# A change to a kernel

A Trainium2 kernel in Tile. Each change is traced through the code before it is run; then its result is given, and at the end why.

## The inputs

From the reference program:

~~~python
D_MODEL = 1024
BATCH = 1
SEQ = 256
DEPTH = 2
N_MIXERS = 2
N_A = (DEPTH + 1) // 2
N_B = DEPTH // 2
SSM_EXPAND = 2
D_INNER = SSM_EXPAND * D_MODEL
SSM_HEAD_DIM = 64
SSM_HEADS = D_INNER // SSM_HEAD_DIM
SSM_GROUPS = 8
SSM_HPG = SSM_HEADS // SSM_GROUPS
SSM_STATE = 128
CONV_K = 4
CONV_DIM = D_INNER + 2 * SSM_GROUPS * SSM_STATE
SSM_IN_DIM = D_INNER + CONV_DIM + SSM_HEADS
NORM_GROUP = D_INNER // SSM_GROUPS
CHUNK = 128
DT_MIN = 0.001
DT_MAX = 0.1
MLA_HEADS = 16
Q_LORA = 384
KV_LORA = 256
QK_NOPE = 64
QK_ROPE = 32
V_DIM = 64
QK_DIM = QK_NOPE + QK_ROPE
MLA_IN_DIM = Q_LORA + KV_LORA + QK_ROPE
ROPE_THETA = 10000.0
Q_BLOCK = 128
D_FF = 2816
EPS = 1e-6
kernel_name = "hybrid_ssd_mla_macaron_trunk"
~~~

The reference program's inputs, by name, type and shape:

~~~text
x: float32 [1, 256, 1024]
positions: int32 [1, 256]
norm_w: float32 [2, 3, 1024]
ffn_w_gate: float32 [2, 2, 1024, 2816]
ffn_w_up: float32 [2, 2, 1024, 2816]
ffn_w_down: float32 [2, 2, 2816, 1024]
ssm_w_in: float32 [1, 1024, 6176]
ssm_conv_w: float32 [1, 4, 4096]
ssm_conv_b: float32 [1, 4096]
ssm_dt_bias: float32 [1, 32]
ssm_a_log: float32 [1, 32]
ssm_d: float32 [1, 32]
ssm_norm_w: float32 [1, 2048]
ssm_w_out: float32 [1, 2048, 1024]
mla_w_in: float32 [1, 1024, 672]
mla_q_a_norm: float32 [1, 384]
mla_kv_a_norm: float32 [1, 256]
mla_w_q_b: float32 [1, 384, 1536]
mla_w_kv_b: float32 [1, 256, 2048]
mla_q_norm: float32 [1, 96]
mla_k_norm: float32 [1, 96]
mla_w_out: float32 [1, 1024, 1024]
~~~

## The kernel

This version passes the check below. Parts that the changes do not touch are left out, as marked.

~~~python
import math
from contextlib import ExitStack
import numpy as np
import concourse.bass as bass
import concourse.tile as tile
from concourse import mybir
from concourse._compat import with_exitstack
F32 = mybir.dt.float32
F32R = mybir.dt.float32r
BF16 = mybir.dt.bfloat16
I32 = mybir.dt.int32
AF = mybir.ActivationFunctionType
ALU = mybir.AluOpType
AX = mybir.AxisListType
PSUM = bass.MemoryType.PSUM
P = 128
T = 256
NB = T // P
D = 1024
KD = D // P
FF = 2816
KF = FF // P
DI = 2048
HD = 64
NH = 32
NG = 8
KC = 4
EPS = 1e-6
QL, KVL, NOPE, ROPE, VD, MH = 384, 256, 64, 32, 64, 16
QK = NOPE + ROPE
UNIT = 8
NARROW = 32
THETA = 10000.0
AHEAD = 4
S_NW, S_CW, S_CB, S_DS, S_SN, S_QA, S_KA = 0, 48, 176, 208, 224, 240, 243
S_DTB, S_AL, S_QN, S_KN, S_QC, S_KC, S_END = 245, 309, 373, 469, 565, 566, 567
C_ID, C_U, C_SL, C_CM, C_NEG, C_I2, C_IF, C_END = 0, 128, 256, 384, 768, 896, 928, 944
def unit_sizes():
    def cut(n):
        return [UNIT] * (n // UNIT) + ([n % UNIT] if n % UNIT else [])
    ffn = [4] * 2 + cut(KF * KD * 2 - 8) + cut(KD * KF)
    narrow = [KD * NARROW // P]
    ssm = narrow + cut(KD * 48) + cut(16 * KD)
    mla = cut(KD * 5) + narrow + ([6, 3] * 2 + [8] * 2) * 2 + cut(64)
    before = ffn + ssm + ffn + ffn
    return before + mla + ffn, len(ffn), len(before)
SIZES, SSM0, MLA0 = unit_sizes()
POOL_UNITS = [SSM0 + n for n in (26, 34, 42)] + [MLA0 + n for n in (15, *range(17, 26))]
EARLY = (MLA0 + 10, MLA0 + 16)
class Stream:
    def __init__(self, nc, wpool, src):
        self.nc, self.pool, self.src = nc, wpool, src
        self.sizes = SIZES
        self.offs = [0]
        for n in self.sizes:
            self.offs.append(self.offs[-1] + n * P * P)
        self.raw, self.parts = {}, {}
        self.loaded = self.split = 0
        self.unit, self.pos = 0, 0
    def load(self, upto):
        while self.loaded < min(upto, len(self.sizes)):
            u = self.loaded
            if u in EARLY:
                self.loaded += 1
                continue
            n = self.sizes[u]
            t = self.pool.tile([P, UNIT * P], F32, tag="raw", name="raw", bufs=AHEAD)
            self.nc.sync.dma_start(
                t[:, : n * P],
                self.src[self.offs[u] : self.offs[u + 1]].rearrange("(p c) -> p c", p=P),
            )
            self.raw[u] = t
            self.loaded += 1
    def cut(self, upto):
        while self.split < min(upto, len(self.sizes)):
            u = self.split
            if u in EARLY:
                self.split += 1
                continue
            n = self.sizes[u] * P
            self.load(u + 1)
            raw = self.raw.pop(u)
            self.split += 1
            if self.sizes[u] == KD * NARROW // P:
                t = self.pool.tile([P, UNIT * P], F32R, tag="whi", name="whi", bufs=4)
                t = t[:, : 2 * n].rearrange("p (k a c) -> p k a c", a=2, c=NARROW)
                src = raw[:, :n].rearrange("p (k c) -> p k c", c=NARROW)
                self.nc.scalar.copy(t[:, :, 0], src)
                self.nc.vector.tensor_tensor(
                    out=t[:, :, 1], in0=src, in1=t[:, :, 0].bitcast(F32), op=ALU.subtract
                )
                self.parts[u] = t
                continue
            hi = self.pool.tile([P, UNIT * P], F32R, tag="whi", name="whi", bufs=4)
            lo = self.pool.tile([P, UNIT * P], F32R, tag="wlo", name="wlo", bufs=4)
            self.nc.scalar.copy(hi[:, :n], raw[:, :n])
            eng = self.nc.gpsimd if u in POOL_UNITS else self.nc.vector
            eng.tensor_tensor(
                out=lo[:, :n], in0=raw[:, :n], in1=hi[:, :n].bitcast(F32), op=ALU.subtract
            )
            self.parts[u] = (hi, lo)
    def early(self, pool, u):
        n = self.sizes[u] * P
        raw = self.pool.tile([P, UNIT * P], F32, tag="raw", name="raw", bufs=AHEAD)
# ... lines 105 to 107 left out
        hi = pool.tile([P, n], F32R, name=f"hi{u}", bufs=1)
        lo = pool.tile([P, n], F32R, name=f"lo{u}", bufs=1)
        self.nc.scalar.copy(hi, raw[:, :n])
        self.nc.gpsimd.tensor_tensor(
            out=lo, in0=raw[:, :n], in1=hi.bitcast(F32), op=ALU.subtract
        )
        self.parts[u] = (hi, lo)
    def ahead(self):
        self.load(self.unit + AHEAD)
        self.cut(self.unit + 3)
    def narrow(self):
        assert self.pos == 0
        self.ahead()
        self.unit += 1
        return self.parts.pop(self.unit - 1)
    def next(self, n=1):
        if self.pos == 0:
            self.ahead()
        hi, lo = self.parts[self.unit]
        s = slice(self.pos * P, (self.pos + n) * P)
        self.pos += n
        assert self.pos <= self.sizes[self.unit]
        if self.pos == self.sizes[self.unit]:
            self.parts.pop(self.unit)
            self.unit, self.pos = self.unit + 1, 0
        return hi[:, s], lo[:, s]
@with_exitstack
def trunk(ctx: ExitStack, tc: tile.TileContext, xt, pos, wts, small, consts, out):
    nc = tc.nc
    cp = ctx.enter_context(tc.tile_pool(name="cp", bufs=1))
    wp = ctx.enter_context(tc.tile_pool(name="wp", bufs=4))
    sp = ctx.enter_context(tc.tile_pool(name="sp", bufs=2))
    dp = ctx.enter_context(tc.tile_pool(name="dp", bufs=1, space=bass.MemoryType.DRAM))
    psa = ctx.enter_context(tc.tile_pool(name="psa", bufs=4, space=PSUM))
    psm = ctx.enter_context(tc.tile_pool(name="psm", bufs=4, space=PSUM))
    sm = cp.tile([P, S_END], F32, name="sm")
    cst = cp.tile([P, C_END], F32, name="cst")
    x = cp.tile([P, KD, T], F32, name="x")
    xp = cp.tile([P, KD, 2, T], F32R, name="xp")
    xh, xl = xp[:, :, 0], xp[:, :, 1]
    ones = cp.tile([P, 1], F32, name="ones")
    nc.gpsimd.memset(ones, 1.0)
    used = cp.tile([P, 1], F32, name="used")
    nc.scalar.copy(used, ones)
    nw = cp.tile([P, KD], F32, name="nw")
    nc.sync.dma_start(nw, small[:, S_NW : S_NW + KD])
    ws = Stream(nc, wp, wts)
# ... lines 155 to 160 left out
    mhalf = cp.tile([P, 32], F32, name="mhalf")
    nc.gpsimd.memset(mhalf, -0.5)
    def acc_ps():
        return psa.tile([P, 2 * T], F32, tag="acc", name="acc")
    def misc_ps():
        return psm.tile([P, 2 * T], F32, tag="misc", name="misc")
    def mm3(o, w, h, l, start, stop):
        nc.tensor.matmul(o, w[0], h, start=start, stop=False)
        nc.tensor.matmul(o, w[0], l, start=False, stop=False)
        nc.tensor.matmul(o, w[1], h, start=False, stop=stop)
    def mm2(o, w, hl, start, stop):
        ops = [
            (o, w[0], hl.rearrange("p a t -> p (a t)")),
            (o[:, :T], w[1], hl[:, 0]),
        ]
        for i, (dst, a, b) in enumerate(ops if start else ops[::-1]):
            nc.tensor.matmul(dst, a, b, start=start and i == 0, stop=stop and i == 1)
    def mm_narrow(o, w, k):
        both = w[:, k].rearrange("p a c -> p (a c)")
        nc.tensor.matmul(o[: 2 * NARROW], both, xh[:, k], start=k == 0, stop=False)
        nc.tensor.matmul(o[: 2 * NARROW], both, xl[:, k], start=False, stop=k == KD - 1)
    def mm3t(o, h, l, w, start, stop):
        nc.tensor.matmul(o, h, w[0], start=start, stop=False)
        nc.tensor.matmul(o, l, w[0], start=False, stop=False)
        nc.tensor.matmul(o, h, w[1], start=False, stop=stop)
    def two_part(hi, lo, src):
        nc.scalar.copy(hi, src)
        nc.vector.tensor_tensor(out=lo, in0=src, in1=hi.bitcast(F32), op=ALU.subtract)
    def scaled_parts(hi, lo, src, w):
        nc.scalar.activation(hi, src, AF.Copy, scale=w)
        nc.vector.scalar_tensor_tensor(
            out=lo, in0=src, scalar=w, in1=hi.bitcast(F32), op0=ALU.mult, op1=ALU.subtract
        )
    def add_square(acc, src, first):
        if first:
            nc.gpsimd.tensor_tensor(out=acc, in0=src, in1=src, op=ALU.mult)
            return
        sq = sp.tile([P, T], F32, tag="sq", name="sq")
        nc.gpsimd.tensor_tensor(out=sq, in0=src, in1=src, op=ALU.mult)
        nc.gpsimd.tensor_tensor(out=acc, in0=acc, in1=sq, op=ALU.add)
    def rs_col(acc, n):
        ps = misc_ps()
# ... lines 203 to 206 left out
        v = sp.tile([P, NB], F32, tag="rsv", name="rsv")
# ... lines 208 to 210 left out
        r = sp.tile([P, NB], F32, tag="rsc", name="rsc", bufs=4)
        nc.gpsimd.tensor_tensor(out=r, in0=v, in1=mhalf[:, :NB], op=ALU.pow)
        return r
    def spread(r):
        ps = misc_ps()
        for b in range(NB):
            nc.tensor.transpose(
                ps[:, b * P : (b + 1) * P], r[:, b : b + 1].broadcast_to([P, P]), ident
            )
        return ps
    tabled = []
    def in_turn(ins):
        if tabled:
            tc.add_manual_dep(
                ins.ins, tabled[-1].ins.name,
                mybir.DependencyInfo(
                    mybir.DependencyClass.NoSync, mybir.DependencyReason.DATA
                ),
                reason="order of tables",
            )
        tabled.append(ins)
    accs = {}
    def use_x(n, d):
        if n is None:
            nc.sync.dma_start(out[:, d], x[:, d])
            return
        w = sm[:, S_NW + n * KD + d : S_NW + n * KD + d + 1] if n else nw[:, d : d + 1]
        scaled_parts(xh[:, d], xl[:, d], x[:, d], w)
        if d == 0:
            accs[n] = sp.tile([P, T], F32, tag="xsq", name="xsq")
        add_square(accs[n], x[:, d], d == 0)
    def make_rs(n, half=False):
        ps = spread(rs_col(accs.pop(n), D))
        rs = sp.tile([P, T], F32, tag="rs", name="rs")
        nc.vector.tensor_copy(rs, ps[:, :T])
        if not half:
            return rs, None
        rh = sp.tile([P, T], F32, tag="rh", name="rh", bufs=1)
        nc.scalar.mul(rh, ps[:, :T], 0.5)
        return rs, rh
    def pair(ap, n=2):
        return ap.unsqueeze(1).broadcast_to([P, n, T])
    def wide(ap):
        return ap.rearrange("p (a t) -> p a t", t=T)
    def ffn(n, nxt, early=()):
        early = list(early)
        with tc.tile_pool(name="fp", bufs=2) as fp:
            ap = fp.tile([P, KF, 2, T], F32R, name="ap", bufs=1)
            def both(ps, tag):
                t = fp.tile([P, T], F32, tag=tag, name=tag)
                nc.scalar.copy(t, ps[:, T:])
                nc.vector.tensor_tensor(out=t, in0=ps[:, :T], in1=t, op=ALU.add)
                return t
            def gated(q, pg, pu):
                g = both(pg, "g")
                u = both(pu, "u")
                nc.vector.tensor_tensor(out=g, in0=g, in1=rs, op=ALU.mult)
                s = fp.tile([P, T], F32, tag="s", name="s")
                in_turn(nc.scalar.activation(s, g, AF.Silu))
                nc.vector.tensor_tensor(out=u, in0=u, in1=s, op=ALU.mult)
                two_part(ap[:, q, 0], ap[:, q, 1], u)
            ps = [misc_ps(), acc_ps(), misc_ps(), acc_ps()]
            for k in range(KD):
                for o in ps:
                    mm2(o, ws.next(), xp[:, k], k == 0, k == KD - 1)
            rs, rh = make_rs(n, True)
            for j in range(2):
                gated(j, ps[2 * j], ps[2 * j + 1])
            for q in range(2, KF):
                pg, pu = misc_ps(), acc_ps()
                for k in range(KD):
                    mm2(pg, ws.next(), xp[:, k], k == 0, k == KD - 1)
                    mm2(pu, ws.next(), xp[:, k], k == 0, k == KD - 1)
                gated(q, pg, pu)
                if early and q % 2 == 0:
                    ws.early(*early.pop(0))
            assert not early
            for d in range(KD):
                ps = acc_ps()
                y = fp.tile([P, T], F32, tag="y", name="y")
                if d < KD - 1:
                    for k in range(KF):
                        mm2(ps, ws.next(), ap[:, k], k == 0, k == KF - 1)
                    nc.scalar.copy(y, ps[:, T:])
                    nc.vector.tensor_tensor(out=y, in0=ps[:, :T], in1=y, op=ALU.add)
                    nc.vector.tensor_tensor(out=y, in0=y, in1=rh, op=ALU.mult)
                else:
                    for k in range(KF):
                        mm3(ps[:, :T], ws.next(), ap[:, k, 0], ap[:, k, 1], k == 0, k == KF - 1)
                    nc.vector.tensor_tensor(out=y, in0=ps[:, :T], in1=rh, op=ALU.mult)
                nc.vector.tensor_tensor(out=x[:, d], in0=x[:, d], in1=y, op=ALU.add)
                use_x(nxt, d)
    def project_out(nk, hl, nxt):
        for d in range(KD):
            ps = acc_ps()
            if d < KD - 1:
                for k in range(nk):
                    mm2(ps, ws.next(), hl[:, k], k == 0, k == nk - 1)
                nc.vector.tensor_tensor(out=x[:, d], in0=x[:, d], in1=ps[:, T:], op=ALU.add)
            else:
                for k in range(nk):
                    mm3(ps[:, :T], ws.next(), hl[:, k, 0], hl[:, k, 1], k == 0, k == nk - 1)
            nc.vector.tensor_tensor(out=x[:, d], in0=x[:, d], in1=ps[:, :T], op=ALU.add)
            use_x(nxt, d)
    def ssm(n, nxt):
        with tc.tile_pool(name="mp", bufs=2) as mp:
            U = cst[:, C_U : C_U + P]
            SL = cst[:, C_SL : C_SL + P]
            yp = mp.tile([P, 16, 2, T], F32R, name="yp", bufs=1)
            yh, yl = yp[:, :, 0], yp[:, :, 1]
            bt = mp.tile([P, NG, T], F32, name="bt", bufs=1)
            ct = mp.tile([P, NG, T], F32, name="ct", bufs=1)
            ups = [mp.tile([P, 2, KC - 1 + T], F32, name=f"up{i}", bufs=1) for i in range(2)]
            for u in ups:
                nc.gpsimd.memset(u[:, :, : KC - 1], 0.0)
            count = [0]
            def proj(o):
                for k in range(KD):
                    mm3(o, ws.next(), xh[:, k], xl[:, k], k == 0, k == KD - 1)
            def conv(ps, tile0, dst):
                up = ups[count[0] % 2]
                count[0] += 1
                nc.vector.tensor_tensor(
                    out=up[:, :, KC - 1 :], in0=wide(ps), in1=pair(rs), op=ALU.mult
                )
                a = mp.tile([P, 2, T], F32, tag="ca", name="ca")
                for j in range(2):
                    t = tile0 + j
                    w = [sm[:, S_CW + t * KC + k : S_CW + t * KC + k + 1] for k in range(KC)]
                    nc.scalar.activation(
                        a[:, j], up[:, j, 0:T], AF.Identity,
                        bias=sm[:, S_CB + t : S_CB + t + 1], scale=w[0],
                    )
                    b = mp.tile([P, T], F32, tag="cb", name="cb")
                    nc.scalar.activation(b, up[:, j, 1 : 1 + T], AF.Copy, scale=w[1])
                    nc.gpsimd.tensor_tensor(out=a[:, j], in0=a[:, j], in1=b, op=ALU.add)
                    nc.gpsimd.tensor_tensor(
                        out=b, in0=up[:, j, 2 : 2 + T], in1=w[2].broadcast_to([P, T]), op=ALU.mult
                    )
                    nc.gpsimd.tensor_tensor(out=a[:, j], in0=a[:, j], in1=b, op=ALU.add)
                    nc.vector.scalar_tensor_tensor(
                        out=a[:, j], in0=up[:, j, 3 : 3 + T], scalar=w[3], in1=a[:, j],
                        op0=ALU.mult, op1=ALU.add,
                    )
                in_turn(nc.scalar.activation(dst, a, AF.Silu))
            pd, pb = acc_ps(), acc_ps()
            wd = ws.narrow()
            for k in range(KD):
                mm_narrow(pd[:, :T], wd, k)
                mm3(pb[:, :T], ws.next(), xh[:, k], xl[:, k], k == 0, k == KD - 1)
            rs, _ = make_rs(n)
            proj(pb[:, T:])
            dtr = mp.tile([2 * NH, T], F32, tag="row", name="dtr", bufs=1)
            nc.vector.tensor_tensor(
                out=dtr, in0=pd[: 2 * NH, :T], in1=rs[: 2 * NH], op=ALU.mult
            )
            conv(pb, 16, bt[:, 0:2])
            def small_tile(name, w=2 * NH):
                return mp.tile([P, w], F32, name=name, bufs=1)
            ps = misc_ps()
            for b in range(NB):
                nc.tensor.transpose(
                    ps[:, b * 2 * NH : (b + 1) * 2 * NH], dtr[:, b * P : (b + 1) * P],
                    ident[: 2 * NH, : 2 * NH],
                )
            halves = ps[:, : 4 * NH].rearrange("p (b a h) -> p a b h", b=NB, a=2)
            v = small_tile("dtv")
            v2 = v.rearrange("p (b h) -> p b h", b=NB)
            bias = sm[:, S_DTB : S_DTB + 2 * NH].rearrange("p (b h) -> p b h", b=NB)
            nc.vector.tensor_tensor(out=v2, in0=halves[:, 0], in1=bias, op=ALU.add)
            nc.vector.tensor_tensor(out=v2, in0=v2, in1=halves[:, 1], op=ALU.add)
            e = small_tile("dte")
            nc.vector.scalar_tensor_tensor(
                out=e, in0=v, scalar=-1.0, in1=v, op0=ALU.mult, op1=ALU.max
# ... lines 385 to 394 left out
            nc.vector.tensor_tensor(out=z2, in0=z, in1=z, op=ALU.mult)
            po = small_tile("dtp")
            nc.vector.tensor_scalar_mul(po, z2, 1.0 / 17.0)
            for c in (15, 13, 11, 9, 7, 5, 3):
# ... lines 399 to 403 left out
            )
            dt = small_tile("dt")
            nc.vector.tensor_scalar_max(v, v, 0.0)
            nc.vector.scalar_tensor_tensor(
                out=dt, in0=po, scalar=2.0, in1=v, op0=ALU.mult, op1=ALU.add
            )
            dta = small_tile("dta")
            nc.vector.scalar_tensor_tensor(
                out=dta, in0=dt, scalar=-1.0, in1=am, op0=ALU.mult, op1=ALU.mult
            )
            pb = acc_ps()
            proj(pb[:, :T])
            proj(pb[:, T:])
            conv(pb, 18, bt[:, 2:4])
            ps = misc_ps()
            nc.tensor.matmul(ps[:, : 2 * NH], U, dta, start=True, stop=True)
            nc.tensor.matmul(ps[:, 2 * NH : 3 * NH], SL, dta[:, :NH], start=True, stop=True)
            bias = small_tile("bias", 3 * NH)
            nc.vector.tensor_scalar_mul(bias[:, : 2 * NH], ps[:, : 2 * NH], -1.0)
            nc.vector.tensor_copy(bias[:, 2 * NH :], ps[:, 2 * NH : 3 * NH])
            ps = misc_ps()
            for b in range(NB):
                nc.tensor.matmul(
                    ps[:NH, b * P : (b + 1) * P], dta[:, b * NH : (b + 1) * NH], U,
                    start=True, stop=True,
                )
            ac = mp.tile([NH, T], F32, tag="row", name="ac", bufs=1)
            nc.scalar.copy(ac, ps[:NH, :T])
            acd = dp.tile([NH, T], F32, name="acd")
            nc.sync.dma_start(acd, ac)
            for i in range(2, 8):
                pb = acc_ps()
                proj(pb[:, :T])
                proj(pb[:, T:])
                dst = bt if i < 4 else ct
                conv(pb, 16 + 2 * i, dst[:, (2 * i) % 8 : (2 * i) % 8 + 2])
            st = {}
            def stage_a(g):
                ps = misc_ps()
                nc.tensor.matmul(ps[:, :T], bt[:, g, :P], ct[:, g], start=True, stop=True)
                nc.tensor.matmul(
                    ps[:, T : T + P], bt[:, g, P:], ct[:, g, P:], start=True, stop=True
                )
                cb = mp.tile([P, 3 * P], F32, tag="cbm", name="cbm")
                nc.vector.tensor_tensor(
                    out=cb, in0=ps[:, : 3 * P], in1=cst[:, C_CM : C_CM + 3 * P], op=ALU.mult
                )
                acb = mp.tile([P, 4, T], F32, tag="acb", name="acb")
                nc.sync.dma_start(
                    acb, acd[4 * g : 4 * g + 4].unsqueeze(0).broadcast_to([P, 4, T])
                )
                ms = []
                for hp in range(2):
                    dec = mp.tile([P, 2, 3 * P], F32, tag="dec", name="dec", bufs=8)
                    for j in range(2):
                        h = 4 * g + 2 * hp + j
                        for o, i, b in ((0, 0, h), (1, 1, 2 * NH + h), (2, 1, NH + h)):
                            nc.vector.tensor_scalar(
                                out=dec[:, j, o * P : (o + 1) * P],
                                in0=acb[:, 2 * hp + j, i * P : (i + 1) * P],
                                scalar1=bias[:, b : b + 1], scalar2=0.0,
                                op0=ALU.add, op1=ALU.min,
                            )
                    in_turn(nc.scalar.activation(dec, dec, AF.Exp))
                    (nc.gpsimd if hp else nc.vector).tensor_tensor(
                        out=dec, in0=dec, in1=cb.unsqueeze(1).broadcast_to([P, 2, 3 * P]),
                        op=ALU.mult,
                    )
                    ms.append(dec)
                st[g, "m"] = ms
            def stage_t(g):
                xs = st[g, "x"]
                ps = misc_ps()
                for b in range(NB):
                    for j in range(2):
                        nc.tensor.transpose(
                            ps[:, (2 * b + j) * P : (2 * b + j + 1) * P],
                            xs[:, j, b * P : (b + 1) * P], ident,
                        )
                xd = mp.tile([P, NB, 4, HD], F32, tag="xd", name="xd")
                nc.vector.tensor_tensor(
                    out=xd, in0=ps.rearrange("p (b h c) -> p b h c", b=NB, h=4),
                    in1=dt.rearrange("p (b h) -> p b h", b=NB)[:, :, 4 * g : 4 * g + 4]
                    .unsqueeze(3).broadcast_to([P, NB, 4, HD]),
                    op=ALU.mult,
                )
                st[g, "xd"] = xd
            def stage_y(g):
                xs, zs, xd, ms = (st.pop((g, k)) for k in ("x", "z", "xd", "m"))
                ps = misc_ps()
                for hp in range(2):
                    for j in range(2):
                        o = ps[j * HD : (j + 1) * HD, hp * T : (hp + 1) * T]
                        nc.tensor.matmul(
                            o, xd[:, 0, 2 * hp + j], ms[hp][:, j, :T], start=True, stop=False
                        )
                        nc.tensor.matmul(
                            o[:, P:], xd[:, 1, 2 * hp + j], ms[hp][:, j, T:],
                            start=False, stop=True,
                        )
                y = mp.tile([P, 2, T], F32, tag="tmp", name="y", bufs=3)
                for j in range(2):
                    t = 2 * g + j
                    nc.vector.scalar_tensor_tensor(
                        out=y[:, j], in0=xs[:, j], scalar=sm[:, S_DS + t : S_DS + t + 1],
                        in1=ps[:, j * T : (j + 1) * T], op0=ALU.mult, op1=ALU.add,
                    )
                gt = mp.tile([P, 2, T], F32, tag="gt", name="gt")
                nc.gpsimd.tensor_tensor(out=gt, in0=y, in1=zs, op=ALU.mult)
                sq = sp.tile([P, T], F32, tag="xsq", name="gsq")
                for j in range(2):
                    add_square(sq, gt[:, j], j == 0)
                st[g, "g"], st[g, "q"] = gt, sq
            def stage_n(g):
                st[g, "r"] = rs_col(st.pop((g, "q")), 2 * P)
            def stage_o(g):
                gt = st.pop((g, "g"))
                ps = spread(st.pop((g, "r")))
                gn = mp.tile([P, 2, T], F32, tag="tmp", name="gn", bufs=3)
                for j in range(2):
                    t = 2 * g + j
                    nc.vector.scalar_tensor_tensor(
                        out=gn[:, j], in0=gt[:, j], scalar=sm[:, S_SN + t : S_SN + t + 1],
                        in1=ps[:, :T], op0=ALU.mult, op1=ALU.mult,
                    )
                two_part(yh[:, 2 * g : 2 * g + 2], yl[:, 2 * g : 2 * g + 2], gn)
            for g in range(NG):
                px = acc_ps()
                proj(px[:, :T])
                proj(px[:, T:])
                xs = mp.tile([P, 2, T], F32, tag="xs", name="xs", bufs=3)
                conv(px, 2 * g, xs)
                st[g, "x"] = xs
                if g:
                    stage_y(g - 1)
                if g > 1:
                    stage_o(g - 2)
                pz = acc_ps()
                proj(pz[:, :T])
                proj(pz[:, T:])
                zt = mp.tile([P, 2, T], F32, tag="tmp", name="zt", bufs=3)
                nc.vector.tensor_tensor(out=zt, in0=wide(pz), in1=pair(rs), op=ALU.mult)
                zs = mp.tile([P, 2, T], F32, tag="zs", name="zs")
                in_turn(nc.scalar.activation(zs, zt, AF.Silu))
                st[g, "z"] = zs
                if g % 2 == 0:
                    stage_a(g)
                    stage_a(g + 1)
                stage_t(g)
                if g:
                    stage_n(g - 1)
            stage_y(NG - 1)
            stage_o(NG - 2)
            stage_n(NG - 1)
            stage_o(NG - 1)
            project_out(16, yp, nxt)
    def angles():
        pi_ = cp.tile([P, NB], I32, name="pi_")
        nc.gpsimd.dma_start(pi_, pos)
        pt = cp.tile([P, NB], F32, name="pt")
        nc.vector.tensor_copy(pt, pi_)
        ang = cp.tile([P, NB, 16], F32, name="ang")
        for b in range(NB):
            nc.vector.tensor_scalar_mul(ang[:, b], cst[:, C_IF : C_IF + 16], pt[:, b : b + 1])
        tn = cp.tile([P, NB, 16], F32, name="tn")
        big = 1.5 * 2.0**23
        nc.vector.tensor_scalar(
            out=tn, in0=ang, scalar1=1.0 / (2 * math.pi), scalar2=big,
            op0=ALU.mult, op1=ALU.add,
        )
        nc.vector.tensor_scalar_add(tn, tn, -big)
        c1 = 6.28125
        c2 = float(np.float32(np.round((2 * math.pi - c1) * 2**21) / 2**21))
        c3 = 2 * math.pi - c1 - c2
        for c in (c1, c2, c3):
            nc.vector.scalar_tensor_tensor(
                out=ang, in0=tn, scalar=-c, in1=ang, op0=ALU.mult, op1=ALU.add
            )
        lim = float(np.nextafter(np.float32(math.pi), np.float32(0)))
        nc.vector.tensor_scalar(
            out=ang, in0=ang, scalar1=lim, scalar2=-lim, op0=ALU.min, op1=ALU.max
        )
        sn = cp.tile([P, NB, 16], F32, name="sn")
        cs = cp.tile([P, NB, 16], F32, name="cs")
        nc.scalar.activation(sn, ang, AF.Sin)
        nc.scalar.activation(cs, ang, AF.Sin, scale=0.5)
        nc.vector.scalar_tensor_tensor(
            out=cs, in0=cs, scalar=-2.0, in1=cs, op0=ALU.mult, op1=ALU.mult
        )
        nc.vector.tensor_scalar_add(cs, cs, 1.0)
        def gained(name, w):
            out = []
            for j, (tab, o) in enumerate(((cs, 0), (sn, 16), (cs, 16), (sn, 0))):
                t = cp.tile([P, NB, 16], F32, name=f"{name}{j}")
                nc.gpsimd.tensor_tensor(
                    out=t, in0=tab, in1=w[:, o : o + 16].unsqueeze(1).broadcast_to([P, NB, 16]),
                    op=ALU.mult,
                )
                out.append(t)
            return out
        return (
            gained("qtab", sm[:, S_QN + NOPE : S_QN + QK]),
            gained("ktab", sm[:, S_KN + NOPE : S_KN + QK]),
        )
    def mla(n, nxt):
        with tc.tile_pool(name="lp", bufs=2) as lp:
            def one(name, shape, dt=F32):
                return lp.tile(shape, dt, name=name, bufs=1)
# ... lines 612 to 629 left out
            def latent(i, ps):
                lat = lp.tile([P, T], F32, tag="lat", name="lat", bufs=3)
                nc.vector.tensor_tensor(out=lat, in0=ps, in1=rs, op=ALU.mult)
                c = S_QA + i if i < 3 else S_KA + i - 3
                scaled_parts(lh[:, i], ll[:, i], lat, sm[:, c : c + 1])
                key = "q" if i < 3 else "kv"
                if i in (0, 3):
                    accs[key] = sp.tile([P, T], F32, tag="xsq", name="xsq")
                add_square(accs[key], lat, i in (0, 3))
            def proj():
                ps = acc_ps()
                for k in range(KD):
                    mm3(ps[:, :T], ws.next(), xh[:, k], xl[:, k], k == 0, k == KD - 1)
                return ps
# ... lines 644 to 684 left out
            def rope(dst, src, nh, tabs):
                a, b = src[:, :, :, :16], src[:, :, :, 16:]
                ts = []
                for j, (part, tab) in enumerate(zip((a, b, b, a), tabs)):
                    t = lp.tile([P, NB, nh, 16], F32, tag=f"ro{j}_{nh}", name="ro", bufs=1)
# ... lines 690 to 699 left out
            def half(i):
                ss = one(f"ss{i}", [P, NB, 3, 8])
                for c in (2 * i, 2 * i + 1):
                    w = [ws.next(3) for _ in range(3)]
                    h0 = 4 * (c % 2)
                    for b in range(NB):
# ... lines 706 to 715 left out
                        sq = lp.tile([P, 4, QK], F32, tag="qsq", name="qsq")
# ... lines 717 to 724 left out
                for b in range(NB):
# ... lines 726 to 732 left out
                    sq = lp.tile([P, 8, NOPE], F32, tag="ksq", name="ksq")
# ... lines 734 to 756 left out
                rope(a, a, 8, qtab)
            def to_heads(dst, src, h0, w=None):
                ps = misc_ps()
                for h in range(2):
# ... lines 761 to 793 left out
            def scores(h, qT, kT):
# ... lines 795 to 802 left out
                mx = lp.tile([P, NB], F32, tag="mx", name="mx", bufs=4)
                sums = lp.tile([P, NB], F32, tag="sums", name="sums", bufs=4)
                pr = lp.tile([P, 3 * P], F32, tag="pr", name="pr", bufs=4)
# ... lines 806 to 817 left out
            def turned(pr):
                ps = misc_ps()
                for i in range(3):
                    c = slice(i * P, (i + 1) * P)
                    nc.tensor.transpose(ps[:, c], pr[:, c], ident)
                pT = lp.tile([P, 3 * P], F32, tag="pT", name="pT", bufs=4)
                nc.vector.tensor_copy(pT, ps[:, : 3 * P])
                return pT
# ... lines 826 to 838 left out
            def out_half(i, d):
                ps = acc_ps()
                for k in range(4):
                    j = 4 * i + k
                    mm3(ps[:, :T], ws.next(), oh[:, j], ol[:, j], k == 0, k == 3)
                nc.vector.tensor_tensor(out=x[:, d], in0=x[:, d], in1=ps[:, :T], op=ALU.add)
                if i == 1:
                    use_x(nxt, d)
            qTs, prs, pTs = {}, {}, {}
            def turn_heads(h):
                kT = lp.tile([QK, 2, T], F32, tag="kT", name="kT", bufs=2)
                to_heads(kT, kc, h, wc)
                qT = lp.tile([QK, 2, T], F32, tag="qT", name="qT", bufs=2)
                to_heads(qT, qc, h)
                qTs[h // 2] = qT, kT
# ... lines 854 to 867 left out
    ps = misc_ps()
# ... lines 869 to 878 left out
    for i, (f, n) in enumerate(plan):
        nxt = n + 1 if i + 1 < len(plan) else None
        if i == 3:
            ep = early.enter_context(tc.tile_pool(name="ep", bufs=1))
# ... lines 883 to 888 left out
def tiles_of(w):
    k, m = w.shape
    return w.reshape(k // P, P, m // P, P).transpose(0, 2, 1, 3)
def packed_weights(a):
    seq = []
    def add(ts):
        seq.append(np.ascontiguousarray(ts.reshape(-1, P, P)))
    def ffn(i, j):
        g, u = tiles_of(a["ffn_w_gate"][i, j]), tiles_of(a["ffn_w_up"][i, j])
        gu = np.stack([g, u])
        add(gu[:, :, :2].transpose(1, 2, 0, 3, 4))
        add(gu[:, :, 2:].transpose(2, 1, 0, 3, 4))
        add(tiles_of(a["ffn_w_down"][i, j]).transpose(1, 0, 2, 3))
    def by_column(w):
        add(tiles_of(w).transpose(1, 0, 2, 3))
    def by_pair(w0, w1):
        add(np.stack([tiles_of(w0)[:, 0], tiles_of(w1)[:, 0]], 1))
    def narrow(w):
        w = w.reshape(KD, P, NARROW).transpose(1, 0, 2).reshape(P, KD * NARROW)
        add(w.reshape(P, -1, P).transpose(1, 0, 2))
    ffn(0, 0)
    w = a["ssm_w_in"][0]
    wz, wx, wb, wc, wd = np.split(w, [DI, 2 * DI, 2 * DI + 1024, 2 * DI + 2048], axis=1)
    narrow(wd)
    by_column(wb)
    by_column(wc)
    for g in range(NG):
        by_column(wx[:, 256 * g : 256 * g + 256])
        by_column(wz[:, 256 * g : 256 * g + 256])
    by_column(a["ssm_w_out"][0])
    ffn(0, 1)
    ffn(1, 0)
    w = a["mla_w_in"][0]
    wq, wkv, wr = np.split(w, [QL, QL + KVL], axis=1)
    by_pair(wq[:, :P], wq[:, P : 2 * P])
    by_column(wq[:, 2 * P :])
    by_column(wkv)
    narrow(wr)
    kv = a["mla_w_kv_b"][0].reshape(KVL, MH, NOPE + VD)
    wk, wv = (
        tiles_of(np.ascontiguousarray(part).reshape(KVL, MH * 64))
        for part in (kv[:, :, :NOPE], kv[:, :, NOPE:])
    )
    wq = tiles_of(a["mla_w_q_b"][0])
    for i in range(2):
        for t, n, c in ((wq, 3, 2 * i), (wq, 3, 2 * i + 1), (wk, 4, i), (wv, 4, i)):
            add(t[:, n * c : n * c + n])
    by_column(a["mla_w_out"][0][:512])
    by_column(a["mla_w_out"][0][512:])
    ffn(1, 1)
    tiles = np.concatenate(seq)
# ... lines 940 to 948 left out
def packed_small(a):
    def cols(v):
        return v.reshape(-1, P).T
    def rows(v):
        return np.broadcast_to(v.reshape(1, -1), (P, v.size))
    def headed(v):
        return np.concatenate([v, v[: P - v.size]]).reshape(P, 1)
    conv = a["ssm_conv_w"][0].reshape(KC, 32, P).transpose(2, 1, 0).reshape(P, 32 * KC)
    parts = [
        cols(a["norm_w"].reshape(-1)), conv, cols(a["ssm_conv_b"][0]),
        cols(np.repeat(a["ssm_d"][0], HD)), cols(a["ssm_norm_w"][0]),
        cols(a["mla_q_a_norm"][0]), cols(a["mla_kv_a_norm"][0]),
        rows(np.tile(a["ssm_dt_bias"][0], 2)), rows(np.tile(a["ssm_a_log"][0], 2)),
        rows(a["mla_q_norm"][0]), rows(a["mla_k_norm"][0]),
        headed(a["mla_q_norm"][0]), headed(a["mla_k_norm"][0]),
    ]
    out = np.ascontiguousarray(np.concatenate(parts, axis=1))
    assert out.shape == (P, S_END)
    return out
def constants():
    i = np.arange(P)
    upper = (i[:, None] <= i[None, :]).astype(np.float32)
    out = np.zeros((P, C_END), np.float32)
    out[:, C_ID : C_ID + P] = np.eye(P)
    out[:, C_U : C_U + P] = upper
    out[:, C_SL : C_SL + P] = (i[:, None] > i[None, :]).astype(np.float32)
    out[:, C_CM : C_CM + 3 * P] = np.concatenate([upper, np.ones((P, P)), upper], axis=1)
    out[:, C_NEG : C_NEG + P] = np.where(i[None, :] > i[:, None], -1e30, 0.0)
    out[:64, C_I2 : C_I2 + NH] = (i[:64, None] % NH == i[None, :NH])
    inv = 1.0 / (THETA ** (np.arange(0, ROPE, 2, dtype=np.float32) / np.float32(ROPE)))
    out[:, C_IF : C_IF + 16] = inv.astype(np.float32)[None]
    return out
def kernel(**inputs):
    import concourse.bacc as bacc
    from concourse.bass_utils import run_bass_kernel_spmd
    a = {k: np.asarray(v) for k, v in inputs.items()}
    xt = np.ascontiguousarray(a["x"][0].T.reshape(KD, P, T).transpose(1, 0, 2))
    arrays = {
        "xt": xt,
        "pos": np.ascontiguousarray(a["positions"][0].reshape(NB, P).T),
        "wts": packed_weights(a),
        "small": packed_small(a),
        "consts": constants(),
    }
    nc = bacc.Bacc("TRN2", target_bir_lowering=False, num_devices=1)
    args = [
        nc.dram_tensor(n, v.shape, mybir.dt.from_np(v.dtype), kind="ExternalInput").ap()
        for n, v in arrays.items()
    ]
    args.append(nc.dram_tensor("out", (P, KD, T), F32, kind="ExternalOutput").ap())
# ... lines 999 to 1004 left out
~~~

## The check

Each version is built for the chip and then run in the instruction-level simulator with its race detector on. The run must end, and the outputs must be finite and agree with the reference within bounds. A version can fail by a data race, a semaphore race, a deadlock, NaN or inf, wrong values, a read of memory that it has not written, or a refusal by the build. The simulator fills memory that was never written with NaN and refuses most reads of bytes that still belong to an earlier tile. Tile gives a tile its slot at its first write; tiles of one tag take their slots in the order in which the code first writes them, while other ready work may be reordered; a deadlock over slots is found when the kernel is built.

## Change 1, to the kernel above

~~~diff
--- before.py
+++ after.py
@@ -31,7 +31,7 @@
 UNIT = 8
 NARROW = 32
 THETA = 10000.0
-AHEAD = 4
+AHEAD, SPLIT = 4, 5
 S_NW, S_CW, S_CB, S_DS, S_SN, S_QA, S_KA = 0, 48, 176, 208, 224, 240, 243
 S_DTB, S_AL, S_QN, S_KN, S_QC, S_KC, S_END = 245, 309, 373, 469, 565, 566, 567
 C_ID, C_U, C_SL, C_CM, C_NEG, C_I2, C_IF, C_END = 0, 128, 256, 384, 768, 896, 928, 944
@@ -40,12 +40,12 @@
         return [UNIT] * (n // UNIT) + ([n % UNIT] if n % UNIT else [])
     ffn = [4] * 2 + cut(KF * KD * 2 - 8) + cut(KD * KF)
     narrow = [KD * NARROW // P]
-    ssm = narrow + cut(KD * 48) + cut(16 * KD)
+    ssm = narrow + [UNIT] * 64
     mla = cut(KD * 5) + narrow + ([6, 3] * 2 + [8] * 2) * 2 + cut(64)
     before = ffn + ssm + ffn + ffn
     return before + mla + ffn, len(ffn), len(before)
 SIZES, SSM0, MLA0 = unit_sizes()
-POOL_UNITS = [SSM0 + n for n in (26, 34, 42)] + [MLA0 + n for n in (15, *range(17, 26))]
+POOL_UNITS = [MLA0 + n for n in (15, *range(17, 26))]
 EARLY = (MLA0 + 10, MLA0 + 16)
 class Stream:
     def __init__(self, nc, wpool, src):
@@ -82,7 +82,7 @@
             raw = self.raw.pop(u)
             self.split += 1
             if self.sizes[u] == KD * NARROW // P:
-                t = self.pool.tile([P, UNIT * P], F32R, tag="whi", name="whi", bufs=4)
+                t = self.pool.tile([P, UNIT * P], F32R, tag="whi", name="whi", bufs=SPLIT)
                 t = t[:, : 2 * n].rearrange("p (k a c) -> p k a c", a=2, c=NARROW)
                 src = raw[:, :n].rearrange("p (k c) -> p k c", c=NARROW)
                 self.nc.scalar.copy(t[:, :, 0], src)
@@ -91,8 +91,8 @@
                 )
                 self.parts[u] = t
                 continue
-            hi = self.pool.tile([P, UNIT * P], F32R, tag="whi", name="whi", bufs=4)
-            lo = self.pool.tile([P, UNIT * P], F32R, tag="wlo", name="wlo", bufs=4)
+            hi = self.pool.tile([P, UNIT * P], F32R, tag="whi", name="whi", bufs=SPLIT)
+            lo = self.pool.tile([P, UNIT * P], F32R, tag="wlo", name="wlo", bufs=SPLIT)
             self.nc.scalar.copy(hi[:, :n], raw[:, :n])
             eng = self.nc.gpsimd if u in POOL_UNITS else self.nc.vector
             eng.tensor_tensor(
@@ -113,8 +113,8 @@
         )
         self.parts[u] = (hi, lo)
     def ahead(self):
-        self.load(self.unit + AHEAD)
-        self.cut(self.unit + 3)
+        self.load(self.unit + SPLIT)
+        self.cut(self.unit + SPLIT - 1)
     def narrow(self):
         assert self.pos == 0
         self.ahead()
@@ -300,26 +300,9 @@
                     nc.vector.tensor_tensor(out=y, in0=ps[:, :T], in1=rh, op=ALU.mult)
                 nc.vector.tensor_tensor(out=x[:, d], in0=x[:, d], in1=y, op=ALU.add)
                 use_x(nxt, d)
-    def project_out(nk, hl, nxt):
-        for d in range(KD):
-            ps = acc_ps()
-            if d < KD - 1:
-                for k in range(nk):
-                    mm2(ps, ws.next(), hl[:, k], k == 0, k == nk - 1)
-                nc.vector.tensor_tensor(out=x[:, d], in0=x[:, d], in1=ps[:, T:], op=ALU.add)
-            else:
-                for k in range(nk):
-                    mm3(ps[:, :T], ws.next(), hl[:, k, 0], hl[:, k, 1], k == 0, k == nk - 1)
-            nc.vector.tensor_tensor(out=x[:, d], in0=x[:, d], in1=ps[:, :T], op=ALU.add)
-            use_x(nxt, d)
     def ssm(n, nxt):
         with tc.tile_pool(name="mp", bufs=2) as mp:
             U = cst[:, C_U : C_U + P]
-            SL = cst[:, C_SL : C_SL + P]
-            yp = mp.tile([P, 16, 2, T], F32R, name="yp", bufs=1)
-            yh, yl = yp[:, :, 0], yp[:, :, 1]
-            bt = mp.tile([P, NG, T], F32, name="bt", bufs=1)
-            ct = mp.tile([P, NG, T], F32, name="ct", bufs=1)
             ups = [mp.tile([P, 2, KC - 1 + T], F32, name=f"up{i}", bufs=1) for i in range(2)]
             for u in ups:
                 nc.gpsimd.memset(u[:, :, : KC - 1], 0.0)
@@ -327,44 +310,50 @@
             def proj(o):
                 for k in range(KD):
                     mm3(o, ws.next(), xh[:, k], xl[:, k], k == 0, k == KD - 1)
-            def conv(ps, tile0, dst):
+            def conv(ps, tiles, dst):
                 up = ups[count[0] % 2]
                 count[0] += 1
                 nc.vector.tensor_tensor(
                     out=up[:, :, KC - 1 :], in0=wide(ps), in1=pair(rs), op=ALU.mult
                 )
                 a = mp.tile([P, 2, T], F32, tag="ca", name="ca")
-                for j in range(2):
-                    t = tile0 + j
-                    w = [sm[:, S_CW + t * KC + k : S_CW + t * KC + k + 1] for k in range(KC)]
+                b = mp.tile([P, 2, T], F32, tag="cb", name="cb")
+                def w(t, k):
+                    return sm[:, S_CW + t * KC + k : S_CW + t * KC + k + 1]
+                for j, t in enumerate(tiles):
                     nc.scalar.activation(
                         a[:, j], up[:, j, 0:T], AF.Identity,
-                        bias=sm[:, S_CB + t : S_CB + t + 1], scale=w[0],
+                        bias=sm[:, S_CB + t : S_CB + t + 1], scale=w(t, 0),
                     )
-                    b = mp.tile([P, T], F32, tag="cb", name="cb")
-                    nc.scalar.activation(b, up[:, j, 1 : 1 + T], AF.Copy, scale=w[1])
-                    nc.gpsimd.tensor_tensor(out=a[:, j], in0=a[:, j], in1=b, op=ALU.add)
-                    nc.gpsimd.tensor_tensor(
-                        out=b, in0=up[:, j, 2 : 2 + T], in1=w[2].broadcast_to([P, T]), op=ALU.mult
-                    )
-                    nc.gpsimd.tensor_tensor(out=a[:, j], in0=a[:, j], in1=b, op=ALU.add)
-                    nc.vector.scalar_tensor_tensor(
-                        out=a[:, j], in0=up[:, j, 3 : 3 + T], scalar=w[3], in1=a[:, j],
-                        op0=ALU.mult, op1=ALU.add,
-                    )
+                    nc.scalar.activation(b[:, j], up[:, j, 1 : 1 + T], AF.Copy, scale=w(t, 1))
+                nc.gpsimd.tensor_tensor(out=a, in0=a, in1=b, op=ALU.add)
+                for k in (2, 3):
+                    for j, t in enumerate(tiles):
+                        nc.vector.scalar_tensor_tensor(
+                            out=a[:, j], in0=up[:, j, k : k + T], scalar=w(t, k), in1=a[:, j],
+                            op0=ALU.mult, op1=ALU.add,
+                        )
                 in_turn(nc.scalar.activation(dst, a, AF.Silu))
-            pd, pb = acc_ps(), acc_ps()
+            st = {}
+            def stage_bc(g, pb=None):
+                if pb is None:
+                    pb = misc_ps()
+                    proj(pb[:, :T])
+                proj(pb[:, T:])
+                bc = mp.tile([P, 2, T], F32, tag="bc", name="bc", bufs=4)
+                conv(pb, (16 + g, 24 + g), bc)
+                st[g, "bc"] = bc
+            pd, pb = misc_ps(), misc_ps()
             wd = ws.narrow()
             for k in range(KD):
                 mm_narrow(pd[:, :T], wd, k)
                 mm3(pb[:, :T], ws.next(), xh[:, k], xl[:, k], k == 0, k == KD - 1)
             rs, _ = make_rs(n)
-            proj(pb[:, T:])
             dtr = mp.tile([2 * NH, T], F32, tag="row", name="dtr", bufs=1)
             nc.vector.tensor_tensor(
                 out=dtr, in0=pd[: 2 * NH, :T], in1=rs[: 2 * NH], op=ALU.mult
             )
-            conv(pb, 16, bt[:, 0:2])
+            stage_bc(0, pb)
             def small_tile(name, w=2 * NH):
                 return mp.tile([P, w], F32, name=name, bufs=1)
             ps = misc_ps()
@@ -411,38 +400,27 @@
             nc.vector.scalar_tensor_tensor(
                 out=dta, in0=dt, scalar=-1.0, in1=am, op0=ALU.mult, op1=ALU.mult
             )
-            pb = acc_ps()
-            proj(pb[:, :T])
-            proj(pb[:, T:])
-            conv(pb, 18, bt[:, 2:4])
+            stage_bc(1)
             ps = misc_ps()
-            nc.tensor.matmul(ps[:, : 2 * NH], U, dta, start=True, stop=True)
-            nc.tensor.matmul(ps[:, 2 * NH : 3 * NH], SL, dta[:, :NH], start=True, stop=True)
-            bias = small_tile("bias", 3 * NH)
-            nc.vector.tensor_scalar_mul(bias[:, : 2 * NH], ps[:, : 2 * NH], -1.0)
-            nc.vector.tensor_copy(bias[:, 2 * NH :], ps[:, 2 * NH : 3 * NH])
+            ones_p = ones.broadcast_to([P, P])
+            nc.tensor.matmul(ps[:, : 2 * NH], U, dta, start=True, stop=False)
+            nc.tensor.matmul(ps[:, NH : 2 * NH], ones_p, dta[:, :NH], start=False, stop=True)
+            bias = small_tile("bias")
+            nc.vector.tensor_scalar_mul(bias, ps[:, : 2 * NH], -1.0)
             ps = misc_ps()
-            for b in range(NB):
-                nc.tensor.matmul(
-                    ps[:NH, b * P : (b + 1) * P], dta[:, b * NH : (b + 1) * NH], U,
-                    start=True, stop=True,
-                )
+            nc.tensor.matmul(ps[:NH, :P], dta[:, :NH], U, start=True, stop=True)
+            nc.tensor.matmul(ps[:NH, P:T], dta[:, NH:], U, start=True, stop=False)
+            nc.tensor.matmul(ps[:NH, P:T], dta[:, :NH], ones_p, start=False, stop=True)
             ac = mp.tile([NH, T], F32, tag="row", name="ac", bufs=1)
             nc.scalar.copy(ac, ps[:NH, :T])
             acd = dp.tile([NH, T], F32, name="acd")
             nc.sync.dma_start(acd, ac)
-            for i in range(2, 8):
-                pb = acc_ps()
-                proj(pb[:, :T])
-                proj(pb[:, T:])
-                dst = bt if i < 4 else ct
-                conv(pb, 16 + 2 * i, dst[:, (2 * i) % 8 : (2 * i) % 8 + 2])
-            st = {}
             def stage_a(g):
+                bc = st.pop((g, "bc"))
                 ps = misc_ps()
-                nc.tensor.matmul(ps[:, :T], bt[:, g, :P], ct[:, g], start=True, stop=True)
+                nc.tensor.matmul(ps[:, :T], bc[:, 0, :P], bc[:, 1], start=True, stop=True)
                 nc.tensor.matmul(
-                    ps[:, T : T + P], bt[:, g, P:], ct[:, g, P:], start=True, stop=True
+                    ps[:, T : T + P], bc[:, 0, P:], bc[:, 1, P:], start=True, stop=True
                 )
                 cb = mp.tile([P, 3 * P], F32, tag="cbm", name="cbm")
                 nc.vector.tensor_tensor(
@@ -457,17 +435,17 @@
                     dec = mp.tile([P, 2, 3 * P], F32, tag="dec", name="dec", bufs=8)
                     for j in range(2):
                         h = 4 * g + 2 * hp + j
-                        for o, i, b in ((0, 0, h), (1, 1, 2 * NH + h), (2, 1, NH + h)):
-                            nc.vector.tensor_scalar(
-                                out=dec[:, j, o * P : (o + 1) * P],
-                                in0=acb[:, 2 * hp + j, i * P : (i + 1) * P],
-                                scalar1=bias[:, b : b + 1], scalar2=0.0,
-                                op0=ALU.add, op1=ALU.min,
-                            )
-                    in_turn(nc.scalar.activation(dec, dec, AF.Exp))
-                    (nc.gpsimd if hp else nc.vector).tensor_tensor(
-                        out=dec, in0=dec, in1=cb.unsqueeze(1).broadcast_to([P, 2, 3 * P]),
-                        op=ALU.mult,
+                        row = acb[:, 2 * hp + j]
+                        in_turn(nc.scalar.activation(
+                            dec[:, j, :T], row, AF.Exp, bias=bias[:, h : h + 1]
+                        ))
+                        in_turn(nc.scalar.activation(
+                            dec[:, j, T:], row[:, P:], AF.Exp, bias=bias[:, NH + h : NH + h + 1]
+                        ))
+                    nc.vector.scalar_tensor_tensor(
+                        out=dec, in0=dec, scalar=1.0,
+                        in1=cb.unsqueeze(1).broadcast_to([P, 2, 3 * P]),
+                        op0=ALU.min, op1=ALU.mult,
                     )
                     ms.append(dec)
                 st[g, "m"] = ms
@@ -526,19 +504,42 @@
                         out=gn[:, j], in0=gt[:, j], scalar=sm[:, S_SN + t : S_SN + t + 1],
                         in1=ps[:, :T], op0=ALU.mult, op1=ALU.mult,
                     )
-                two_part(yh[:, 2 * g : 2 * g + 2], yl[:, 2 * g : 2 * g + 2], gn)
+                yh = mp.tile([P, 2, T], F32R, tag="yh", name="yh", bufs=3)
+                yl = mp.tile([P, 2, T], F32R, tag="yl", name="yl", bufs=3)
+                two_part(yh, yl, gn)
+                st[g, "y"] = yh, yl
+            outs = []
+            def stage_out(g):
+                yh, yl = st.pop((g, "y"))
+                if not outs:
+                    outs.extend(acc_ps() for _ in range(KD // 2))
+                for d in range(KD):
+                    o = outs[d // 2][:, d % 2 * T : (d % 2 + 1) * T]
+                    for k in range(2):
+                        mm3(
+                            o, ws.next(), yh[:, k], yl[:, k],
+                            g == 0 and d % 2 == 0 and k == 0,
+                            g == NG - 1 and d % 2 == 1 and k == 1,
+                        )
+                    if g == NG - 1 and d % 2 == 1:
+                        xd2 = x[:, d - 1 : d + 1]
+                        nc.vector.tensor_tensor(
+                            out=xd2, in0=xd2, in1=wide(outs[d // 2]), op=ALU.add
+                        )
+                        use_x(nxt, d - 1)
+                        use_x(nxt, d)
             for g in range(NG):
-                px = acc_ps()
+                px = misc_ps()
                 proj(px[:, :T])
                 proj(px[:, T:])
                 xs = mp.tile([P, 2, T], F32, tag="xs", name="xs", bufs=3)
-                conv(px, 2 * g, xs)
+                conv(px, (2 * g, 2 * g + 1), xs)
                 st[g, "x"] = xs
                 if g:
                     stage_y(g - 1)
                 if g > 1:
                     stage_o(g - 2)
-                pz = acc_ps()
+                pz = misc_ps()
                 proj(pz[:, :T])
                 proj(pz[:, T:])
                 zt = mp.tile([P, 2, T], F32, tag="tmp", name="zt", bufs=3)
@@ -552,11 +553,16 @@
                 stage_t(g)
                 if g:
                     stage_n(g - 1)
+                if g + 2 < NG:
+                    stage_bc(g + 2)
+                if g > 1:
+                    stage_out(g - 2)
             stage_y(NG - 1)
             stage_o(NG - 2)
             stage_n(NG - 1)
+            stage_out(NG - 2)
             stage_o(NG - 1)
-            project_out(16, yp, nxt)
+            stage_out(NG - 1)
     def angles():
         pi_ = cp.tile([P, NB], I32, name="pi_")
         nc.gpsimd.dma_start(pi_, pos)
@@ -910,12 +916,22 @@
     w = a["ssm_w_in"][0]
     wz, wx, wb, wc, wd = np.split(w, [DI, 2 * DI, 2 * DI + 1024, 2 * DI + 2048], axis=1)
     narrow(wd)
-    by_column(wb)
-    by_column(wc)
+    def bc(g):
+        by_column(wb[:, P * g : P * g + P])
+        by_column(wc[:, P * g : P * g + P])
+    def out(g):
+        by_column(a["ssm_w_out"][0][256 * g : 256 * g + 256])
+    bc(0)
+    bc(1)
     for g in range(NG):
         by_column(wx[:, 256 * g : 256 * g + 256])
         by_column(wz[:, 256 * g : 256 * g + 256])
-    by_column(a["ssm_w_out"][0])
+        if g + 2 < NG:
+            bc(g + 2)
+        if g > 1:
+            out(g - 2)
+    out(NG - 2)
+    out(NG - 1)
     ffn(0, 1)
     ffn(1, 0)
     w = a["mla_w_in"][0]
~~~

### Trace

1. Hunks in order.
 - `SPLIT = 5`: whi and wlo slots go 4 to 5; raw stays at 4.
 - `[UNIT] * 64` replaces two cuts; three SSM units leave `POOL_UNITS`.
 - `ahead` loads to unit+5 and cuts to unit+4.
 - `project_out`, `SL`, `yp`, `bt` and `ct` go.
 - `conv` takes a list of tiles; b becomes [P,2,T].
 - `stage_bc` adds tag bc with 4 slots; projections move from acc to misc banks.
 - `bias` shrinks to 2·NH; `ac` gains a chunk-0 total.
 - `stage_a`: Exp reads `acb` directly, and the minimum moves after it.
 - yh and yl get 3 slots; `stage_out` accumulates in four acc banks.
 - `packed_weights` is reordered.

2. Stream counts. The old SSM cuts gave 384/8 = 48 plus 128/8 = 16 units, so 64 is the same. At unit 0, `load(5)` requests five raw tiles over four slots. Does the fifth DMA block its own release? Slot 0 is released by the ACT and subtract reads of raw 0. Beyond raw 0's own earlier load, those need only hi and lo slots 0, which are free, and nothing behind the fifth DMA on the sync queue. The DMA waits and then proceeds. Later trips hold two raws.

3. whi lifetime. In steady state four units are live, u to u+3, and the fifth slot is the retiring one. At the narrow unit N, `wd` stays live while unit N+1 calls `cut(N+5)`: N to N+4 is five tiles in five slots. In `half`, `w` holds A while B's call cuts to B+3, again five. The rest of `half` is partly left out, but its margin is the former one, since depth and slots each grew by one.

4. Weight order. Code consumes narrow, B0, C0, B1, C1, then per g: two x columns, two z columns, B and C of g+2, out(g-2). The packer emits `bc(0)`, `bc(1)`, then x, z, `bc(g + 2)`, `out(g - 2)`, and finally out(6) and out(7). For out, `by_column` on 256 rows gives d outer, k inner with two k, as `stage_out` reads. For g=0, 3 and 7 the sequences agree. Conv tiles 16+g and 24+g match the old B and C starts at 16 and 24.

5. conv. ACT writes both halves of `a` and `b`, the Pool engine adds them in SBUF, then DVE adds taps 2 and 3 from `up`, whose first three columns are memset. Scalars are [P,1] columns of `sm`. No Pool operand is PSUM.

6. Output banks. For bank d//2, start is true only at g=0, even d, k=0, and only on that call's first matmul. The Trainium skill's PSUM page says such a start clears bits over the whole 2 KiB bank, and that a later matmul overwrites where the bit is clear. The odd half's first matmul therefore overwrites, and later ones add. Does any later start hit these banks? Every other ssm projection now uses `misc_ps()`, so none does. The four acc slots are all held, but ssm requests no other acc tile. The read `in1=wide(outs[d // 2])` follows the odd d's last matmul, which is the final write into that bank.

7. misc slots. At the opening, pd and pb are open, then `make_rs` asks for one tile in `rs_col` (partly left out) and one in `spread`: four. The next, the dt transpose, waits for pd's reader `dtr`, which needs only rs. In trip g each misc tile is drained by an operation needing no later misc tile, so no cycle over slots shows. `in_turn` chains follow code order, and bc(g+2) has its Silu after the Exps of trip g.

8. Slot ages. bc tiles 0 and 1 are read by `stage_a` at g=0 before tiles 2 and 3 are needed at g=2; four slots suffice. yh(g-2) is written by `stage_o` and used by `stage_out` in the same trip.

9. Is the new decay algebra right? Write c0 and c1 for the in-chunk cumulative sums and S for chunk 0's sum. `bias` is -c0 for the first NH columns and -(c1+S) for the second, because the ones matmul adds S over `ps[:, NH : 2 * NH]` with start false on set bits. `ac` holds c0, then c1+S. Block 0 is c0[t]-c0[s], block 1 is c1[t]+S-c0[s], block 2 is c1[t]-c1[s]. All three match the former values. The [P,1] `ones` broadcast as an operand has a writer, `nc.gpsimd.memset(ones, 1.0)`.

10. What does Exp now see above the diagonal? Formerly `op0=ALU.add, op1=ALU.min` with 0.0 held every argument at or below zero. Now `AF.Exp, bias=bias[:, h : h + 1]` receives c0[t]-c0[s] with t < s. Since `dta` is -dt·am, c0 falls with t and this difference is positive. At t=0, s=127 it is the sum of 127 values dt·am. fp32 exp overflows above about 88.7, so a mean dt·am above 0.70 gives inf. DT_MAX is 0.1 before the input shifts softplus; with a rate am of 8 or more, a head near the top of that range gets there. The inputs' `a_log` draw is not printed, so the size is likely rather than proved.

11. Does a line close it? `op0=ALU.min` with scalar 1.0 turns inf into 1, and the mask in `cb` makes it 0, so the final output would be finite and right. That repair comes one instruction late: ACT has already stored inf into `dec`. Whether the simulator rejects an intermediate inf is not settled by the printed lines, though a failure by inf is part of the check. The Trainium skill's ScalarE page describes high saturation for Exp but gives no clamp to a finite value.

12. Space. wp grows by 8 KiB. In ssm, yp (32 KiB), bt and ct (8 KiB each) go, against bc at 8 and yh/yl at 12. The mla pool is partly left out, so its total cannot be formed.

13. Forecast. Weights, slots, PSUM flags and algebra close. The one open place is the unclamped Exp, met in `stage_a(0)`, where a fast-decaying head would write inf to `dec` before the minimum. The remaining doubt is the decay rates and whether an inf later clamped counts. The expected first failure is an inf on the way.

Verdict before the run: it produces NaN or inf (chance of passing: 45 in 100).

### Result

The version produced NaN or inf.

~~~text
NonfiniteError: dt.float32@acb_2456_set:[[1024, 128], [1, 256]]_acted has 1088 nonfinite elements, 3.3203125%
~~~

## Trying a fix

Step 10 found it: the unclamped Exp reads `row` of `acb`, whose partition row is 1024 elements, 256 of them read here. The 1088 nonfinite values are 3.32% of 128·256 results. The repair restores the add and minimum before Exp; `op0=ALU.min` afterwards is too late.

~~~diff
--- before.py
+++ after.py
@@ -437,10 +437,15 @@
                         h = 4 * g + 2 * hp + j
                         row = acb[:, 2 * hp + j]
-                        in_turn(nc.scalar.activation(
-                            dec[:, j, :T], row, AF.Exp, bias=bias[:, h : h + 1]
-                        ))
-                        in_turn(nc.scalar.activation(
-                            dec[:, j, T:], row[:, P:], AF.Exp, bias=bias[:, NH + h : NH + h + 1]
-                        ))
+                        nc.vector.tensor_scalar(
+                            out=dec[:, j, :T], in0=row,
+                            scalar1=bias[:, h : h + 1], scalar2=0.0,
+                            op0=ALU.add, op1=ALU.min,
+                        )
+                        nc.vector.tensor_scalar(
+                            out=dec[:, j, T:], in0=row[:, P:],
+                            scalar1=bias[:, NH + h : NH + h + 1], scalar2=0.0,
+                            op0=ALU.add, op1=ALU.min,
+                        )
+                    in_turn(nc.scalar.activation(dec, dec, AF.Exp))
                     nc.vector.scalar_tensor_tensor(
                         out=dec, in0=dec, scalar=1.0,
~~~

Every Exp argument in `stage_a` is now at most 0, so its result cannot overflow. The two writes cover all 384 columns of each half of `dec`, and valid decays keep their values. No tile or slot is added, and the later minimum at 1.0 is harmless. The risk is a fault after `stage_a(0)` that the stop hid, chiefly in the output banks or the reordered stream; both were recounted in the trace. Chance of passing: 87 in 100.

The patched version passed the check.

The run confirms that clamping before Exp suffices for the check; the version that failed had only the later `op0=ALU.min`. The patched version was not run on a chip. The patch cures the fault. It gives up one part of the change, Exp reading `acb` directly with its bias, and keeps the two-column-block `bias`, the output banks and the new stream order. The later minimum at 1.0 is now redundant.

## Why change 1 failed

The deciding rule is the check's own: a nonfinite result of an activation, here Exp, fails even if a later instruction would remove it. Before the change `op0=ALU.add, op1=ALU.min` with `scalar2=0.0` stood ahead of Exp. On a chip (not run) the arithmetic of the minimum with 1.0 would turn inf into 1 and the zeros of `C_CM` would remove it, so only the checker objects, as far as the code shows.

The trace in hindsight. The forecast was right, and step 10 decided it. Step 11 says that the ScalarE page gives no clamp to a finite value; that page does speak of clamping out-of-range inputs to ±max, but the forecast did not rest on this. The result settles two doubts: the drawn decay rates are large enough, and an inf that a later instruction would remove still fails. Step 10 guessed at the `a_log` draw, which is not printed, and step 13's `stage_a(0)` is likely but not named by the message. The pass of the patched version agrees with steps 4, 6 and 9 on the weight order, the output banks and the decay algebra. Steps 3, 7 and 12 leaned partly on left-out lines of `half`, `rs_col` and the mla pool.

To carry over. When a clamp or mask moves from before an exponential to after it, bound the argument over the discarded triangle too: a later minimum can make the output right while the exponential's own result is already inf and fails the check.
